# A change to a kernel

A Trainium2 kernel in raw Bass. Each change is traced through the code before it is run; then its result is given, and at the end why.

## The inputs

From the reference program:

~~~python
D_MODEL = 1024
BATCH = 1
SEQ = 256
DEPTH = 2
GRID_W = 64
CHUNK = 128
EPS = 1e-6
MIX_WIDTH = D_MODEL
RET_HEADS = 8
RET_DH = (MIX_WIDTH // 2) // RET_HEADS
RET_WIDTH = RET_HEADS * RET_DH
ROPE_BASE = 10000.0
NA_HEADS = 8
NA_DH = (MIX_WIDTH // 2) // NA_HEADS
NA_WIDTH = NA_HEADS * NA_DH
NA_WIN_R = 8
NA_WIN_C = 16
NA_QBLK = 16
AB_IN_DIM = 4 * RET_WIDTH + 3 * NA_WIDTH
SSD_INNER = 2 * D_MODEL
SSD_HEADDIM = 64
SSD_HEADS = SSD_INNER // SSD_HEADDIM
SSD_GROUPS = 4
SSD_HPG = SSD_HEADS // SSD_GROUPS
SSD_STATE = 128
SSD_CONV = 5
SSD_XBC = SSD_INNER + 2 * SSD_GROUPS * SSD_STATE
SSD_IN_DIM = SSD_INNER + SSD_XBC + 2 * SSD_HEADS
FFN_DIM = 2816
FFN_CONV = 3
N_EVEN = (DEPTH + 1) // 2
N_ODD = DEPTH // 2
DEPTH_2 = 1
HEAD_DIM = 64
MOBA_HEADS = 8
NSA_HEADS = 8
NSA_GROUPS = 2
NSA_HPG = NSA_HEADS // NSA_GROUPS
N_HEADS_TOTAL = MOBA_HEADS + NSA_HEADS
MOBA_WIDTH = MOBA_HEADS * HEAD_DIM
NSA_WIDTH = NSA_HEADS * HEAD_DIM
NSA_KV_WIDTH = NSA_GROUPS * HEAD_DIM
def setup_inputs(seed=0):
    out = dict(first_inputs(seed))
    for name, value in second_inputs(seed + 1).items():
        if name != "x":
            out[name + "_2"] = value
    return out
def setup_inputs(seed=0):
    import zlib
    import numpy as np
    out = dict(_drawn_inputs(seed))
    spreads = {}
    factors = {'c_conv_b': 3.436,
     'norm_w_2': 5.67,
     'q_norm_a_2': 8.0,
     'k_norm_a_2': 8.0,
     'q_norm_b_2': 8.0,
     'k_norm_cmp_2': 8.0,
     'k_norm_sel_2': 8.0,
     'k_norm_win_2': 8.0,
     'cmp_pos_k_2': 8.0,
     'cmp_w1_k_2': 4.325,
     'cmp_w2_k_2': 4.534,
     'cmp_pos_v_2': 8.0,
     'rel_bias_2': 3.754}
    for name, (base, spread) in spreads.items():
        noise = np.random.default_rng([zlib.crc32(name.encode()), seed]).standard_normal(out[name].shape)
        drawn = base * np.exp(spread * noise) if base else spread * noise
        out[name] = jnp.asarray(drawn.astype(out[name].dtype))
    for name, factor in factors.items():
        out[name] = (out[name] * factor).astype(out[name].dtype)
    return out
~~~

## The kernel

This version passes the check below. Parts that the changes do not touch are left out, as marked.

~~~python
from contextlib import ExitStack
import numpy as np
import concourse.bass as bass
from concourse import mybir
ALU = mybir.AluOpType
ACT = mybir.ActivationFunctionType
F32 = mybir.dt.float32
F32R = mybir.dt.float32r
AXX = mybir.AxisListType.X
P = 128
S = 256
NT = S // P
D = 1024
KD = D // P
EPS = 1e-6
NEG = -1e30
DH = 64
NH = 8
FF = 2816
FI = FF // 256
# ... lines 21 to 25 left out
GW = 64
NRAW, NHI, NLO = 4, 3, 3
SLOT = 2048
# ... lines 29 to 37 left out
    def done(self, family, key=0, by=1):
        s = self.sem(family)
        self.count[family] += by
        assert (family, key) not in self.marks or by == 16, (family, key)
        self.marks[(family, key)] = self.count[family]
        return s, by
    def at(self, family, key=0):
        s = self.sem(family)
        if self.known is None:
            return s, max(1, self.marks.get((family, key), 1))
        return s, self.known[(family, key)]
def bc(ap, axis, n):
    a = ap.unsqueeze(axis)
    shape = list(a.shape)
    shape[axis] = n
    return a.to_broadcast(shape)
def shape_constants():
    i = np.arange(P)
    ident = np.eye(P)
# ... lines 57 to 67 left out
    kc = np.arange(GW)
    c0 = np.clip(qc - 8, 0, GW - 16)[:, None]
    nm = np.where((kc[None] >= c0) & (kc[None] < c0 + 16), 0.0, NEG)
# ... lines 71 to 77 left out
    at, n = {}, 0
    for name, a in parts:
        at[name] = (n, n + a.shape[1])
        n += a.shape[1]
    table = np.concatenate([a.astype(np.float32) for _, a in parts], 1)
    pfb = np.concatenate([pf, pb], 1).astype(np.float32)
# ... lines 84 to 89 left out
    negs = np.tile(np.where(dd >= 0, 0.0, NEG)[None, :], (16, 1)).astype(np.float32)
    return at, table, pfb, onehot, negs
CONST_AT, CONST_TABLE, CONST_PFB, CONST_ONEHOT, CONST_NEGS = shape_constants()
NCONST = CONST_TABLE.shape[1]
# ... lines 94 to 101 stand in the diff
    rows.append(("ssdn", r(I["c_norm_g"][0])))
# ... lines 103 to 112 left out
def build(nc, I, out, known):
    ctx = ExitStack()
    with ctx:
        C = Counts(nc, ctx, known)
        done, at = C.done, C.at
        def sb(name, shape, dt=F32):
            return ctx.enter_context(nc.sbuf_tensor(name, shape, dt))
        PS = ctx.enter_context(nc.psum_tensor("PS", [P, 8, 512], F32))
        x = sb("x", [P, NT, D])
        hn = sb("hn", [P, NT, D])
# ... lines 123 to 126 left out
        raw = [sb(f"raw{i}", [P, SLOT]) for i in range(NRAW)]
        whi = [sb(f"whi{i}", [P, SLOT], F32R) for i in range(NHI)]
        wlo = [sb(f"wlo{i}", [P, SLOT], F32R) for i in range(NLO)]
        gpost = sb("gpost", [P, D])
        cst = sb("cst", [P, NCONST])
        rows = vector_rows(I)
        col_at, n = {}, 0
        for name, ap in rows:
# ... lines 135 to 137 left out
            col_at[name] = n
# ... lines 139 to 148 stand in the diff
        ident = cc("ident")
        def col(name, j=0):
            c = col_at[name] + j
            return cols[:, c:c + 1]
        slots, slot_no = [], {}
        def add(name, parts, width):
# ... lines 155 to 203 left out
        for n, nm in enumerate(("kc", "vc")):
# ... lines 205 to 211 left out
        for nm in ("k", "v"):
# ... lines 213 to 215 left out
        for n in range(2):
            tm(("GA", n), w2, GM + 512 * n)
            tm(("GB", n), w2, GM + D + 512 * n)
            wide((("YA", n), 0), I["w_branch_a_2"][0], 0, 512 * n, 4, 512)
# ... lines 220 to 225 stand in the diff
            if len(shape) == 2:
                v = v.rearrange("p (a b) -> p a b", a=shape[0])
            elif len(shape) == 3:
                v = v.rearrange("p (a b c) -> p a b c", a=shape[0], b=shape[1])
            return v
# ... lines 231 to 234 left out
        pfb = view(10240, 2, 512)
# ... lines 236 to 239 left out
        brow = A[:, 14516:14532]
        zt = [view(1024 * i, NT, 512) for i in range(2)]
        xs = [view(2048 + 1024 * i, NT, 512) for i in range(2)]
# ... lines 243 to 248 left out
        cvb = view(10496, 6, S)
# ... lines 250 to 256 stand in the diff
        vsw = view(7168, NT, 2, P)
# ... lines 258 to 265 left out
        kcm = view(13696, 2, P)
# ... lines 267 to 287 stand in the diff
        toe = nc.dram_tensor("t5_rows", [16, P, 384], F32, kind="Internal").ap()
        narep = nc.dram_tensor("na_rows", [NH, GW, 465], F32, kind="Internal").ap()
# ... lines 290 to 299 stand in the diff
                        .then_inc(*done(f"w_raw{n % NRAW}", n, 16))
            sp.wait_ge(*at("x", (5, NT - 1)))
            sp.dma_start(out[0].rearrange("(t p) d -> p t d", p=P), x[:, :, :]).then_inc(*done("stored", 0, 16))
            sp.wait_ge(*at("stored", 0))
# ... lines 304 to 309 stand in the diff
                nc.gpsimd.tensor_tensor(wlo[n % NLO][:, 0:width], raw[n % NRAW][:, 0:width],
                                        whi[n % NHI][:, 0:width].bitcast(F32), ALU.subtract)\
                    .then_inc(*done("w_lo", n))
        @block.tensor
        def _(pe):
            mm = nc.tensor.matmul
            def three(o, wh, wl, ah, al, first, last, moving_w):
                if moving_w:
                    mm(o, ah, wh, start=first, stop=False)
                    mm(o, ah, wl, start=False, stop=False)
                    return mm(o, al, wh, start=False, stop=last)
# ... lines 321 to 359 stand in the diff
            def to_T(name, src, nk, b0):
                for k in range(nk):
                    for t in range(NT):
                        i = tr(PS[:, b0 + k // 2, (k % 2) * S + t * P:(k % 2) * S + (t + 1) * P],
                               src[:, t, k * P:(k + 1) * P], ident)
# ... lines 365 to 374 stand in the diff
                for i in range(FI + 1):
# ... lines 376 to 402 stand in the diff
            pe.wait_ge(*read(("rk", 1)))
            slot_fm(("nq", 0), 2)
            slot_fm(("nq", 1), 3)
            pe.wait_ge(*at("rT", ("rq", 1)))
            pe.wait_ge(*at("rT", ("rk", 1)))
# ... lines 408 to 480 left out
            pe.wait_ge(*read(("nv", 1)))
            pe.wait_ge(*read(("nk", 1)))
            pe.wait_ge(*at("gn_c", 1))
            attention("na", [operands(h, nqT, nkT, h // 2, lambda c, h=h: nv[:, c, h * DH:(h + 1) * DH], False)
                             for h in range(NH)], lambda i: None)
# ... lines 486 to 498 stand in the diff
            i.then_inc(*done("cums"))
# ... lines 500 to 512 stand in the diff
                    slot_fm((("bc", g), 0), 0)
            def ssd(g):
# ... lines 515 to 518 left out
                else:
                    pe.wait_ge(*at("T_lo", (("y", g - 1), 3)))
# ... lines 521 to 568 left out
                if g == SG - 1:
# ... lines 570 to 576 stand in the diff
            out_proj("mo1", 8, lambda k: (8 + k) % 16)
# ... lines 578 to 584 stand in the diff
                if a >= 2:
                    pe.wait_ge(*at("hT", (a - 2, 1)))
                to_T(nm, hn[:, :, 512 * (a % 2):512 * (a % 2) + 512], 4, 4 + 2 * (a % 2))
            pe.wait_ge(*read(("qa", 1)))
# ... lines 589 to 598 left out
            pe.wait_ge(*read(("vc", 0)))
            slot_tm(("gb", 0), 0, 0, True, True, 24, 8)
            head_T("ksv", 3)
            pe.wait_ge(*read(("gb", 1)))
# ... lines 603 to 605 left out
            for a, nm in enumerate("kv"):
# ... lines 607 to 613 stand in the diff
                            c, kk = k * 256 + m * P, 8 * j + k
# ... lines 615 to 618 left out
                    i.then_inc(*done("w_used", n))
# ... lines 620 to 648 left out
            def g_blocks(n):
                for a, nm in enumerate(("GA", "GB")):
                    if n == 0:
                        pe.wait_ge(*read((("za", "zb")[a], 1)))
                    else:
                        pe.wait_ge(*read(((nm, n - 1), 1)))
                    block_tm((nm, n), 2 * a)
# ... lines 656 to 662 stand in the diff
                               for h in range(NH)], lambda i: None)
# ... lines 664 to 670 left out
            pe.wait_ge(*at("T_lo", ("y2", KD - 1)))
            y_blocks(0)
            g_blocks(1)
# ... lines 674 to 681 stand in the diff
            def high(upto):
                while nxt[0] <= min(upto, NS - 1):
                    n = nxt[0]
                    parts, width = slots[n]
                    act.wait_ge(*at(f"w_raw{n % NRAW}", n))
                    if n >= NHI:
                        act.wait_ge(*at("w_used", n - NHI))
                    act.activation(whi[n % NHI][:, 0:width], raw[n % NRAW][:, 0:width], ACT.Copy)\
                        .then_inc(*done("w_hi", n))
                    nxt[0] += 1
            def used(name):
                n = slot_no[name]
                high(n + 2)
                act.wait_ge(*at("w_used", n))
                high(n + 3)
            def sqrt_of(key, o, i, width):
                act.activation(o, i, ACT.Sqrt, scale=1.0 / width, bias=eps[0:o.shape[0], 0:1]).then_inc(*done("root", key))
            def T_hi(name, nk, kt0, b0, gains):
                for k in range(nk):
                    if k % 2 == 0:
                        act.wait_ge(*at("turned", (name, k + 1)))
                    src = PS[:, b0 + k // 2, (k % 2) * S:(k % 2 + 1) * S]
                    g = gains(k)
# ... lines 705 to 721 stand in the diff
            def ffn(l):
                for i in range(FI + 1):
                    if i < FI:
                        for q in range(4):
# ... lines 726 to 730 left out
                            act.activation(fac[i % 2][:, q, :],
                                           PS[:, 2 * (i % 2) + q // 2, (q % 2) * S:(q % 2 + 1) * S], ACT.Identity,
                                           scale=col(f"fw{l}1", j), bias=col(f"fb{l}", j)).then_inc(*done("f_ctr", (l, i, q)))
# ... lines 734 to 736 left out
                        if i >= 2:
                            act.wait_ge(*at("w_used", slot_no[("D", l, i - 2)]))
# ... lines 739 to 768 stand in the diff
                act.activation(spx[:, 1, 0:n], spx[:, 0, 0:n], ACT.Abs).then_inc(*done("sp_abs", key))
                act.wait_ge(*at("sp_abs", key))
                act.activation(spx[:, 2, 0:n], spx[:, 1, 0:n], ACT.Exp, scale=-1.0).then_inc(*done("sp_exp", key))
# ... lines 772 to 779 stand in the diff
                        i = act.activation(dst[:, t, :], PS[:, b0 + t, :], func, scale=scale)
# ... lines 781 to 840 left out
                        e.then_inc(*done("a_pt", (tag, j)))
# ... lines 842 to 852 stand in the diff
                act.dma_start(dtt[:, 4 + r, 0:w], I[nm].rearrange("a b c -> a (b c)").to_broadcast([P, w]))\
                    .then_inc(*done("load_ssd", 0, 16))
            act.dma_start(dtt[:, 6, 0:32], I["c_d_skip"].to_broadcast([P, 32])).then_inc(*done("load_ssd", 0, 16))
# ... lines 856 to 907 left out
            for j in range(5):
# ... lines 909 to 919 stand in the diff
                    src = bass.AP(toe.tensor, (NH * k + h) * P * 384 + 127, [[383, P], [1, S]])
# ... lines 921 to 948 left out
            head_norm("qb", 2)
# ... lines 950 to 956 stand in the diff
            used(("gb", 0))
# ... lines 958 to 977 left out
            act.activation(cpt[:, :, :], PS[:, 5, 0:S].rearrange("p (a b) -> p a b", a=2), ACT.Copy).then_inc(*done("c_pte"))
# ... lines 979 to 983 left out
            def g_evac(n):
# ... lines 985 to 991 stand in the diff
            high(slot_no[(("YB", 0), 0)] + 2)
# ... lines 993 to 997 left out
        def _(dve):
            tt, ts, stt3 = nc.vector.tensor_tensor, nc.vector.tensor_scalar, nc.vector.scalar_tensor_tensor
            lk = lambda ins: link(dve, "dve", ins)
            def T_lo(name, nk, kt0, b0, gains):
                for k in range(nk):
                    if k % 2 == 0:
                        dve.wait_ge(*at("T_hi", (name, k + 1)))
                    src = PS[:, b0 + k // 2, (k % 2) * S:(k % 2 + 1) * S]
                    g = gains(k)
                    stt3(out=Tl[:, kt0 + k, :], in0=src, scalar=1.0 if g is None else g,
                         in1=Th[:, kt0 + k, :].bitcast(F32), op0=ALU.mult, op1=ALU.subtract)\
# ... lines 1009 to 1035 stand in the diff
                return stt3(out=dst[:, a:a + n], in0=src[:, b:b + n], scalar=ws, in1=dst[:, a:a + n], op0=ALU.mult, op1=ALU.add)
            def ffn(l):
                for i in range(FI):
# ... lines 1039 to 1053 left out
                    tt(fpr[p][:, :, :], fac[p][:, 0:2, :], fac[p][:, 2:4, :], ALU.mult).then_inc(*done("f_prod", (l, i)))
                    dve.wait_ge(*at("f_ahi", (l, i)))
# ... lines 1056 to 1061 stand in the diff
                ts(w(3), w(2), 1.0, None, ALU.add).then_inc(*done("sp_u", key))
# ... lines 1063 to 1068 left out
                lk(tt(w(7), w(7), w(4), ALU.mult))
# ... lines 1070 to 1088 stand in the diff
            softplus("ret", 16, lg)
            lk(ts(lg, lg, -1.0, None, ALU.mult))
            def rope(nm, a, b0):
                dve.wait_ge(*at("w_used", slot_no[(nm, 1)]))
                for t in range(NT):
# ... lines 1094 to 1098 left out
                    for hf in range(2):
                        sn = bc(cc("sin")[:, DH * t + 32 * hf:DH * t + 32 * hf + 32], 1, NH)
                        i = tt(h3(tmp)[:, :, 32 * hf:32 * hf + 32], h3(src)[:, :, 32 * (1 - hf):32 * (1 - hf) + 32], sn, ALU.mult)
# ... lines 1102 to 1107 stand in the diff
            def decay(h):
# ... lines 1109 to 1149 left out
            def attention(tag, n, bias, causal, write):
# ... lines 1151 to 1156 left out
                for i in range(n + 2):
                    if i < n:
# ... lines 1159 to 1161 left out
                        for t in range(NT):
                            nk = P if causal and t == 0 else S
                            o = nc.vector.tensor_tensor_reduce(
                                out=sc[i % 2][:, t, 0:nk], in0=PS[:, 4 + i % 2, t * S:t * S + nk], in1=bias(i, t),
                                scale=1.0, scalar=-3e38, op0=ALU.add, op1=ALU.max,
                                accum_out=st[:, 64 + 2 * (i % 4) + t:65 + 2 * (i % 4) + t])
# ... lines 1168 to 1173 left out
            def na_write(j, rc, o):
# ... lines 1175 to 1184 stand in the diff
            for t in range(NT):
# ... lines 1186 to 1192 stand in the diff
                .then_inc(*done("la"))
            dve.wait_ge(*at("la"))
            def ssd_conv(g, j):
# ... lines 1196 to 1198 left out
                for k in (0, 1, 3, 4):
                    for m in range(2):
                        i = taps(cvb[:, 2 * j + m, :], PS[:, b, m * S:(m + 1) * S], col(f"cw{k}", ch(m)), k - 2)
# ... lines 1202 to 1209 stand in the diff
                c, r, hf = u // 4, (u // 2) % 2, u % 2
# ... lines 1211 to 1215 left out
            def ssd(g):
# ... lines 1217 to 1270 left out
                dve.wait_ge(*at("root", ("s", g)))
# ... lines 1272 to 1276 left out
            for j in range(3):
# ... lines 1278 to 1287 stand in the diff
                    dve.wait_ge(*at("q_sq", (nm, t)))
                    i = nc.vector.tensor_reduce(st[:, 104 + 8 * t:112 + 8 * t], h3(sqb[:, t, :]), AXX, ALU.add)
                i.then_inc(*done("q_ss", nm))
                dve.wait_ge(*at("root", ("q", nm)))
                lk(nc.vector.reciprocal(st[:, 136:152], st[:, 120:136]))
                if a >= 2:
                    dve.wait_ge(*at("turned", (("qa", "ka")[a - 2], 3)))
# ... lines 1295 to 1308 left out
            def windows(a, b):
# ... lines 1310 to 1317 left out
                i.then_inc(*done("read_v", (("kc", "vc")[a], 0)))
                dve.wait_ge(*read((("kc", "vc")[a], 0)))
            dve.wait_ge(*at("w_used", slot_no[("vc", 0)]))
# ... lines 1321 to 1327 stand in the diff
                    .then_inc(*done("x_lo", a))
# ... lines 1329 to 1388 left out
            for n in range(2):
                for a, nm in enumerate(("YA", "YB")):
                    dve.wait_ge(*read(((("GA", "GB")[a], n), 1)))
                    dve.wait_ge(*at("w_used", slot_no[((nm, n), 0)]))
# ... lines 1393 to 1405 stand in the diff
                for hf in range(2):
# ... lines 1407 to 1434 left out
~~~

## The check

Each version is built for the chip and then run in the instruction-level simulator with its race detector on. The run must end, and the outputs must be finite and agree with the reference within bounds. A version can fail by a data race, a semaphore race, a deadlock, NaN or inf, wrong values, a read of memory that it has not written, or a refusal by the build. The simulator fills memory that was never written with NaN and refuses most reads of bytes that still belong to an earlier tile.

## Change 1, to the kernel above

~~~diff
--- before.py
+++ after.py
@@ -94,8 +94,8 @@
 def vector_rows(I):
     r = lambda ap: ap.rearrange("(k p) -> k p", p=P)
     rows = []
+    rows.append(("mix1", r(I["norm_mix_pre"][1])))
     for l in range(2):
-        rows.append((f"mix{l}", r(I["norm_mix_pre"][l])))
         rows.append((f"ffn{l}", r(I["norm_ffn_pre"][l])))
     rows.append(("sec", r(I["norm_w_2"][0])))
     rows.append(("gn", r(I["ab_ret_gn_g"][0])))
@@ -139,10 +139,12 @@
             n += k
         NR = -(-(n + 1) // P)
         qn = NR * P
-        cols = sb("cols", [P, NR * P + 8])
+        cols = sb("cols", [P, NR * P + 16])
+        col_at["mix0"] = NR * P + 8
         st = sb("st", [P, 160])
         eps = sb("eps", [P, 1])
-        A = sb("arena", [P, 15000])
+        sqj = sb("sqj", [P, 512])
+        A = sb("arena", [P, 14800])
         def cc(name):
             a, b = CONST_AT[name]
             return cst[:, a:b]
@@ -220,6 +222,7 @@
             wide((("YB", n), 0), I["w_branch_b_2"][0], 0, 512 * n, 4, 512)
         dn("fo", I["w_out_2"][0], 4)
         NS = len(slots)
+        by_vector = {slot_no[("D", l, i)] for l in range(2) for i in range(FI)}
         def view(a, *shape):
             n = int(np.prod(shape))
             v = A[:, a:a + n]
@@ -250,7 +253,6 @@
         qk = view(12032, 2, NT, P)
         stt = view(12544, 2, 512)
         dtt = view(13568, 12, 64)
-        ssx = view(14336, 0 or 1, 512)
         qaT, kaT, qbT = (view(1024 * i, 4, S) for i in range(3))
         va, za, zb = (view(3072 + 1024 * i, NT, 512) for i in range(3))
         kswT = view(6144, 4, S)
@@ -267,21 +269,24 @@
         kcT = view(13952, 32)
         w2c = view(13984, 2, 2, DH)
         gb = view(14240, NT, 24)
-        cpr = view(14300, NT, P)
-        cpt = view(14560, NT, P)
+        cpr = view(14288, NT, P)
+        cpt = view(14544, NT, P)
         sg = [view(1024 * i, NT, 512) for i in range(2)]
         fac = [view(1024 * i, 4, S) for i in range(2)]
         fpr = [view(2048 + 512 * i, 2, S) for i in range(2)]
-        rowb = view(0, NR + 1, P)
-        oneh = A[0:32, 1024:1408]
-        negs = A[0:16, 1408:1792]
-        relb = A[0:32, 1792:1808]
+        rowb = view(6144, NR + 1, P)
+        rowm = A[0:8, 7040:7168]
+        oneh = A[0:32, 7168:7552]
+        negs = A[0:16, 7552:7936]
+        relb = A[0:32, 7936:7952]
         t5r = A[0:16, 13600:13984]
         chain = {}
         def link(eng, name, ins):
             chain[name] = chain.get(name, 0) + 1
             ins.then_inc(*done(name + "_chain", chain[name]))
             eng.wait_ge(*at(name + "_chain", chain[name]))
+        def low(n):
+            return at("w_lo_v" if n in by_vector else "w_lo", n)
         def read(key):
             by_scalar = known is None or ("read_a", key) in known
             return at("read_a" if by_scalar else "read_v", key)
@@ -290,10 +295,28 @@
         block = ctx.enter_context(nc.Block())
         @block.sync
         def _(sp):
-            sp.dma_start(x[:, :, :], I["x"][0].rearrange("(t p) d -> p t d", p=P)).then_inc(*done("load_x", 0, 16))
+            def set_up_loads():
+                sp.dma_start(cst[:, P:NCONST], I["const_table"][:, P:NCONST]).then_inc(*done("load_cst", 0, 16))
+                sp.wait_ge(*at("rows_clear"))
+                for name, ap in rows:
+                    c = col_at[name]
+                    sp.dma_start(rowb[c % P:c % P + ap.shape[0], c // P, :], ap).then_inc(*done("load_rows", 0, 16))
+                for j, nm in enumerate(("q_norm_a_2", "k_norm_a_2", "q_norm_b_2", "k_norm_sel_2", "k_norm_win_2", "k_norm_cmp_2")):
+                    sp.dma_start(rowb[j:j + 1, NR, :].rearrange("p (r d) -> p r d", r=2),
+                                 bc(I[nm], 1, 2)).then_inc(*done("load_rows", 0, 16))
+                sp.dma_start(oneh, I["const_onehot"]).then_inc(*done("load_t5", 0, 16))
+                sp.dma_start(negs, I["const_negs"]).then_inc(*done("load_t5", 0, 16))
+                sp.dma_start(relb, I["rel_bias_2"]).then_inc(*done("load_t5", 0, 16))
+                sp.dma_start(brow, I["ab_ret_decay_logit"].rearrange("a b c -> a (b c)").to_broadcast([P, 16]))\
+                    .then_inc(*done("load_dl", 0, 16))
+                sp.dma_start(narep, bc(I["ab_na_rpb"][0].rearrange("h a b -> h (a b)"), 1, GW)).then_inc(*done("na_rows", 0, 16))
+            for t in range(NT):
+                sp.dma_start(x[:, t, :], I["x"][0, t * P:(t + 1) * P]).then_inc(*done(f"load_x{t}", 0, 16))
             for n, (parts, width) in enumerate(slots):
+                if n == NRAW:
+                    set_up_loads()
                 if n >= NRAW:
-                    sp.wait_ge(*at("w_lo", n - NRAW))
+                    sp.wait_ge(*low(n - NRAW))
                 for (nk, nc_, a, b), src in parts:
                     dst = raw[n % NRAW][:, 0:nk * nc_].rearrange("p (k c) -> p k c", k=nk)[:, :, a:b]
                     sp.dma_start(dst, src.rearrange("(k p) c -> p k c", p=P))\
@@ -304,6 +327,8 @@
         @block.gpsimd
         def _(pool):
             for n, (parts, width) in enumerate(slots):
+                if n in by_vector:
+                    continue
                 pool.wait_ge(*at("w_hi", n))
                 if n >= NLO:
                     pool.wait_ge(*at("w_used", n - NLO))
@@ -321,39 +346,44 @@
                 mm(o, wh, ah, start=first, stop=False)
                 mm(o, wh, al, start=False, stop=False)
                 return mm(o, wl, ah, start=False, stop=last)
-            def slot_tm(name, b0, kt0, first, last, ncol=512, nk=4):
+            def slot_tm(name, b0, kt0, first, last, ncol=512, nk=4, fresh=None):
                 n = slot_no[name]
-                pe.wait_ge(*at("w_lo", n))
+                pe.wait_ge(*low(n))
                 h, l = whi[n % NHI], wlo[n % NLO]
                 for k in range(nk):
+                    if fresh:
+                        pe.wait_ge(*at("T_lo", (fresh, kt0 % KD + k)))
                     for t in range(NT):
                         i = three(PS[:, b0 + t, 0:ncol], h[:, k * ncol:(k + 1) * ncol], l[:, k * ncol:(k + 1) * ncol],
                                   Th[:, kt0 + k, t * P:(t + 1) * P], Tl[:, kt0 + k, t * P:(t + 1) * P],
                                   first and k == 0, last and k == nk - 1, True)
                 i.then_inc(*done("w_used", n))
-            def block_tm(name, b0):
-                slot_tm((name, 0), b0, 0, True, False)
-                slot_tm((name, 1), b0, 4, False, True)
-            def slot_fm(name, b):
+            def block_tm(name, b0, fresh=None):
+                slot_tm((name, 0), b0, 0, True, False, fresh=fresh)
+                slot_tm((name, 1), b0, 4, False, True, fresh=fresh)
+            def slot_fm(name, b, fresh=None):
                 n = slot_no[name]
-                pe.wait_ge(*at("w_lo", n))
+                pe.wait_ge(*low(n))
                 h, l = whi[n % NHI], wlo[n % NLO]
                 for m in range(2):
                     for k in range(KD):
+                        if fresh and m == 0:
+                            pe.wait_ge(*at("T_lo", (fresh, k)))
                         c = k * 256 + m * P
                         i = three(PS[:, b, m * S:(m + 1) * S], h[:, c:c + P], l[:, c:c + P], Th[:, k, :], Tl[:, k, :],
                                   k == 0, k == KD - 1, False)
                 i.then_inc(*done("w_used", n))
             def slot_dn(name, ah, al, first, last):
                 n = slot_no[name]
-                pe.wait_ge(*at("w_lo", n))
+                pe.wait_ge(*low(n))
                 h, l = whi[n % NHI], wlo[n % NLO]
-                for k in range(2):
-                    for t in range(NT):
-                        for hf in range(2):
-                            c = k * D + hf * 512
-                            i = three(PS[:, 4 + 2 * t + hf, :], h[:, c:c + 512], l[:, c:c + 512], ah(k, t), al(k, t),
-                                      first and k == 0, last and k == 1, True)
+                for k, t in ((0, 0), (1, 0), (0, 1), (1, 1)) if last else ((0, 0), (0, 1), (1, 0), (1, 1)):
+                    for hf in range(2):
+                        c = k * D + hf * 512
+                        i = three(PS[:, 4 + 2 * t + hf, :], h[:, c:c + 512], l[:, c:c + 512], ah(k, t), al(k, t),
+                                  first and k == 0, last and k == 1, True)
+                    if last and (k, t) == (1, 0):
+                        i.then_inc(*done("sum_0", n))
                 i.then_inc(*done("w_used", n))
             def tr(o, src, idn):
                 return nc.tensor.transpose(o, src, idn)
@@ -365,10 +395,11 @@
                     i.then_inc(*done("turned", (name, k)))
             def norm_T(l):
                 pe.wait_ge(*at("n_hn", (l, NT - 1)))
-                to_T(("n", l), hn, KD, 0)
-                pe.wait_ge(*at("T_lo", (("n", l), KD - 1)))
-            def out_proj(name, n, kt_of):
+                to_T(("n", l), hn, KD, 4)
+            def out_proj(name, n, kt_of, fresh=None):
                 for j in range(n):
+                    if fresh:
+                        pe.wait_ge(*at("T_lo", (fresh, 2 * j + 1)))
                     slot_dn((name, j), lambda k, t: Th[:, kt_of(2 * j + k), t * P:(t + 1) * P],
                             lambda k, t: Tl[:, kt_of(2 * j + k), t * P:(t + 1) * P], j == 0, j == n - 1)
             def ffn(l):
@@ -376,27 +407,33 @@
                     if i < FI:
                         if i >= 2:
                             pe.wait_ge(*at("f_conv", (l, i - 2)))
-                        slot_fm(("G", l, i), 2 * (i % 2))
+                        slot_fm(("G", l, i), 2 * (i % 2), ("n", 2 * l + 1) if i == 0 else None)
+                        if i == 0:
+                            pe.wait_ge(*at("T_lo", (("n", 2 * l + 1), KD - 1)))
                         slot_fm(("V", l, i), 2 * (i % 2) + 1)
                     if i >= 1:
                         pe.wait_ge(*at("f_alo", (l, i - 1)))
                         p = (i - 1) % 2
                         slot_dn(("D", l, i - 1), lambda k, t: aTh[:, p, k, t * P:(t + 1) * P],
                                 lambda k, t: aTl[:, p, k, t * P:(t + 1) * P], i == 1, i == FI)
-            pe.wait_ge(*at("load_cst"))
+            pe.wait_ge(*at("load_ident"))
+            pe.wait_ge(*at("load_mix0"))
+            tr(PS[:, 0, 0:8], rowm, ident[0:8, 0:8]).then_inc(*done("mix0_T"))
+            norm_T(0)
+            pe.wait_ge(*at("mix0_col"))
+            block_tm("rq", 0, ("n", 0))
             pe.wait_ge(*at("load_rows"))
             for r in range(NR):
-                i = tr(PS[:, r // 4, (r % 4) * P:(r % 4 + 1) * P], rowb[:, r, :], ident)
-            i = tr(PS[:, 3, 0:8], rowb[0:8, NR, :], ident[0:8, 0:8])
+                i = tr(PS[:, 4 + r // 4, (r % 4) * P:(r % 4 + 1) * P], rowb[:, r, :], ident)
+            i = tr(PS[:, 6, 0:8], rowb[0:8, NR, :], ident[0:8, 0:8])
             pe.wait_ge(*at("load_t5"))
-            mm(PS[0:16, 2, 0:384], relb, oneh, start=True, stop=True).then_inc(*done("set_up"))
-            pe.wait_ge(*at("t5_sum"))
-            pe.wait_ge(*at("cols"))
-            norm_T(0)
-            block_tm("rq", 0)
+            mm(PS[0:16, 7, 0:384], relb, oneh, start=True, stop=True).then_inc(*done("set_up"))
             block_tm("rk", 2)
+            pe.wait_ge(*at("load_cst"))
             pe.wait_ge(*read(("rq", 1)))
             block_tm("rv", 0)
+            pe.wait_ge(*at("cols_act"))
+            pe.wait_ge(*at("cols"))
             for a, nm in enumerate(("rq", "rk")):
                 pe.wait_ge(*at("rope", (nm, 1)))
                 to_T(nm, rqk[a], 4, 4 + 2 * a)
@@ -486,13 +523,11 @@
             pe.wait_ge(*at("y0"))
             pe.wait_ge(*at("a_o", ("na", NH - 1)))
             to_T("y0", hn, KD, 0)
-            pe.wait_ge(*at("T_lo", ("y0", KD - 1)))
-            out_proj("mo0", 4, lambda k: 8 + k)
+            out_proj("mo0", 4, lambda k: 8 + k, "y0")
             norm_T(1)
             ffn(0)
             norm_T(2)
-            pe.wait_ge(*at("T_lo", (("n", 2), KD - 1)))
-            slot_tm(("dt", 0), 0, 0, True, True, 64, 8)
+            slot_tm(("dt", 0), 0, 0, True, True, 64, 8, fresh=("n", 2))
             pe.wait_ge(*at("la"))
             for j, (m, c, dr) in enumerate((("gt", 0, 0), ("lt", 1, 1), ("le", 1, 0), ("ge", 0, 1))):
                 i = mm(PS[:, 4, 32 * j:32 * j + 32], cc(m), dtt[:, 2 + c, 32 * dr:32 * dr + 32], start=True, stop=True)
@@ -500,13 +535,13 @@
             def ssd_slot(g, j):
                 if j == 0:
                     if g >= 1:
-                        pe.wait_ge(*read((("bc", g - 1), 0)))
+                        pe.wait_ge(*at("c_cnv", (g - 1, 2)))
                     slot_tm((("z", g), 0), 0, 0, True, False)
                 elif j == 1:
                     slot_tm((("z", g), 1), 0, 4, False, True)
                 elif j in (2, 3):
                     if g >= 1:
-                        pe.wait_ge(*read((("xs", g - 1), j - 2)))
+                        pe.wait_ge(*at("c_cnv", (g - 1, j - 2)))
                     slot_fm((("xs", g), j - 2), j)
                 else:
                     pe.wait_ge(*read((("z", g), 1)))
@@ -570,7 +605,7 @@
                     pe.wait_ge(*at("T_lo", (("y", g), 3)))
             for j in range(5):
                 if j == 0:
-                    pe.wait_ge(*at("dt_in"))
+                    pe.wait_ge(*at("sp_x", "ssd"))
                 ssd_slot(0, j)
             for g in range(SG):
                 ssd(g)
@@ -578,7 +613,7 @@
             norm_T(3)
             ffn(1)
             norm_T(4)
-            block_tm("qa", 0)
+            block_tm("qa", 0, ("n", 4))
             block_tm("ka", 2)
             def head_T(nm, a):
                 pe.wait_ge(*read((nm, 1)))
@@ -607,7 +642,7 @@
                 pe.wait_ge(*at("x_lo", a))
                 for j in range(2):
                     n = slot_no[("w1" + nm, j)]
-                    pe.wait_ge(*at("w_lo", n))
+                    pe.wait_ge(*low(n))
                     h, l = whi[n % NHI], wlo[n % NLO]
                     for m in range(2):
                         for k in range(8):
@@ -656,7 +691,7 @@
             def y_blocks(n):
                 for a, nm in enumerate(("YA", "YB")):
                     if n:
-                        pe.wait_ge(*at("mrg", (n - 1, a)))
+                        pe.wait_ge(*at("mrg_p", (n - 1, a)))
                     slot_tm(((nm, n), 0), 4 + 2 * a, 8 + 4 * a, True, True)
             pe.wait_ge(*read(("va", 1)))
             attention("moba", [operands(h, qaT, kaT, h // 2, lambda c, h=h: va[:, c, h * DH:(h + 1) * DH], True)
@@ -674,8 +709,7 @@
             y_blocks(1)
             pe.wait_ge(*at("mrg", (1, 1)))
             to_T("mrg", hn, KD, 0)
-            pe.wait_ge(*at("T_lo", ("mrg", KD - 1)))
-            out_proj("fo", 4, lambda k: k)
+            out_proj("fo", 4, lambda k: k, "mrg")
         @block.scalar
         def _(act):
             nxt = [0]
@@ -705,17 +739,37 @@
                     act.activation(Th[:, kt0 + k, :], src, ACT.Identity, scale=1.0 if g is None else g)\
                         .then_inc(*done("T_hi", (name, k)))
             def norm(l, gain):
-                act.wait_ge(*at("n_ss", l))
-                sqrt_of(("n", l), st[:, 2:4], st[:, 0:2], D)
-                T_hi(("n", l), KD, 0, 0, lambda k: col(gain, k))
-            def post(l, last, vec):
-                used(last)
-                for j in range(4):
-                    i = act.activation(hn[:, j // 2, (j % 2) * 512:(j % 2 + 1) * 512], PS[:, 4 + j, :], ACT.Square,
-                                       accum_out=st[:, 4 + j:5 + j])
-                i.then_inc(*done("p_ss", l))
-                act.wait_ge(*at("p_sum", l))
-                sqrt_of(("p", l), st[:, 10:12], st[:, 8:10], D)
+                for t in range(NT):
+                    if l:
+                        act.wait_ge(*at("x", (l - 1, t)))
+                    else:
+                        act.wait_ge(*at("eps"))
+                        act.wait_ge(*at(f"load_x{t}"))
+                    act.activation(hn[:, t, :], x[:, t, :], ACT.Square, accum_out=st[:, t:t + 1]).then_inc(*done("n_ss", (l, t)))
+                    act.wait_ge(*at("n_ss", (l, t)))
+                    sqrt_of(("n", l, t), st[:, 2 + t:3 + t], st[:, t:t + 1], D)
+                if l == 0:
+                    act.wait_ge(*at("mix0_T"))
+                    act.activation(cols[:, col_at["mix0"]:col_at["mix0"] + 8], PS[:, 0, 0:8], ACT.Copy)\
+                        .then_inc(*done("mix0_col"))
+                    high(0)
+                    act.wait_ge(*at("mix0_col"))
+                T_hi(("n", l), KD, 0, 4, lambda k: col(gain, k))
+            def post(l, last):
+                n = slot_no[last]
+                high(n + 2)
+                act.activation(st[:, 157:158], eps[:, 0:1], ACT.Sqrt)
+                for t in range(NT):
+                    act.wait_ge(*at(("sum_0", "w_used")[t], n))
+                    for hf in range(2):
+                        b = 4 + 2 * t + hf
+                        if (t, hf) != (0, 0):
+                            act.wait_ge(*at("p_ss", (l, (0, 0, 1)[2 * t + hf - 1], (0, 1, 0)[2 * t + hf - 1])))
+                        act.activation(sqj[:, :], PS[:, b, :], ACT.Square, accum_out=st[:, b:b + 1])\
+                            .then_inc(*done("p_ss", (l, t, hf)))
+                    act.wait_ge(*at("p_sum", (l, t)))
+                    sqrt_of(("p", l, t), st[:, 10 + t:11 + t], st[:, 8 + t:9 + t], D)
+                high(n + 3)
             def load_gpost(l):
                 src = (I["norm_mix_post"], I["norm_ffn_post"])[l % 2][l // 2:l // 2 + 1, :]
                 act.dma_start(gpost[:, :], src.to_broadcast([P, D])).then_inc(*done("load_gpost", l, 16))
@@ -739,30 +793,17 @@
                         act.wait_ge(*at("f_prod", (l, i)))
                         act.activation(aTh[:, i % 2, :, :], fpr[i % 2][:, :, :], ACT.Copy).then_inc(*done("f_ahi", (l, i)))
                         high(slot_no[("V", l, i)] + 3)
-            act.wait_ge(*at("rows_clear"))
-            act.dma_start(cst[:, :], I["const_table"]).then_inc(*done("load_cst", 0, 16))
-            for name, ap in rows:
-                c = col_at[name]
-                act.dma_start(rowb[c % P:c % P + ap.shape[0], c // P, :], ap).then_inc(*done("load_rows", 0, 16))
-            for j, nm in enumerate(("q_norm_a_2", "k_norm_a_2", "q_norm_b_2", "k_norm_sel_2", "k_norm_win_2", "k_norm_cmp_2")):
-                act.dma_start(rowb[j:j + 1, NR, :].rearrange("p (r d) -> p r d", r=2),
-                              bc(I[nm], 1, 2)).then_inc(*done("load_rows", 0, 16))
-            act.dma_start(oneh, I["const_onehot"]).then_inc(*done("load_t5", 0, 16))
-            act.dma_start(negs, I["const_negs"]).then_inc(*done("load_t5", 0, 16))
-            act.dma_start(relb, I["rel_bias_2"]).then_inc(*done("load_t5", 0, 16))
-            act.dma_start(brow, I["ab_ret_decay_logit"].rearrange("a b c -> a (b c)").to_broadcast([P, 16]))\
-                .then_inc(*done("load_dl", 0, 16))
-            act.dma_start(narep, bc(I["ab_na_rpb"][0].rearrange("h a b -> h (a b)"), 1, GW)).then_inc(*done("na_rows", 0, 16))
-            load_gpost(0)
-            act.wait_ge(*at("set_up"))
-            act.wait_ge(*at("eps"))
-            for b in range((NR + 3) // 4):
-                n = min(4, NR - 4 * b) * P
-                i = act.activation(cols[:, 512 * b:512 * b + n], PS[:, b, 0:n], ACT.Copy)
-            i.then_inc(*done("cols_act"))
-            act.wait_ge(*at("t5_sum"))
-            act.dma_start(toe, bc(t5r, 1, P)).then_inc(*done("t5_out", 0, 16))
-            act.dma_start(pfb[:, :, :], I["const_pfb"].rearrange("p (a b) -> p a b", a=2)).then_inc(*done("load_pfb", 0, 16))
+            act.dma_start(cst[:, 0:P], I["const_table"][:, 0:P]).then_inc(*done("load_ident", 0, 16))
+            act.dma_start(rowm, I["norm_mix_pre"][0].rearrange("(k p) -> k p", p=P)).then_inc(*done("load_mix0", 0, 16))
+            def set_up():
+                act.wait_ge(*at("set_up"))
+                for b in range((NR + 3) // 4):
+                    n = min(4, NR - 4 * b) * P
+                    i = act.activation(cols[:, 512 * b:512 * b + n], PS[:, 4 + b, 0:n], ACT.Copy)
+                i.then_inc(*done("cols_act"))
+                act.wait_ge(*at("t5_sum"))
+                act.dma_start(toe, bc(t5r, 1, P)).then_inc(*done("t5_out", 0, 16))
+                act.dma_start(pfb[:, :, :], I["const_pfb"].rearrange("p (a b) -> p a b", a=2)).then_inc(*done("load_pfb", 0, 16))
             def softplus(key, neg, n):
                 spx = spxs[key]
                 act.wait_ge(*at("sp_x", key))
@@ -772,8 +813,11 @@
                 act.wait_ge(*at("sp_u", key))
                 act.activation(spx[:, 4, 0:n], spx[:, 3, 0:n], ACT.Ln).then_inc(*done("sp_ln", key))
             norm(0, "mix0")
+            high(3)
+            load_gpost(0)
+            high(slot_no[("rk", 0)] + 1)
+            set_up()
             softplus("ret", True, 16)
-            high(2)
             def copy_block(nm, dst, b0, scale=1.0, func=ACT.Copy):
                 for t in range(NT):
                     if func == ACT.Copy:
@@ -842,11 +886,11 @@
             high(slot_no[("rg", 1)] + 3)
             attention("na", NH, False)
             T_hi("y0", KD, 8, 0, lambda k: col("gn", k) if k < 4 else None)
-            post(0, ("mo0", 3), 0)
+            post(0, ("mo0", 3))
             norm(1, "ffn0")
             load_gpost(1)
             ffn(0)
-            post(1, ("D", 0, FI - 1), 1)
+            post(1, ("D", 0, FI - 1))
             norm(2, "mix1")
             load_gpost(2)
             for r, (nm, w) in enumerate((("c_dt_bias", 64), ("c_a_log", 64))):
@@ -909,11 +953,11 @@
                 ssd_evac(0, j)
             for g in range(SG):
                 ssd(g)
-            post(2, ("mo1", 7), 2)
+            post(2, ("mo1", 7))
             norm(3, "ffn1")
             load_gpost(3)
             ffn(1)
-            post(3, ("D", 1, FI - 1), 3)
+            post(3, ("D", 1, FI - 1))
             norm(4, "sec")
             def load_tb(k):
                 for h in range(NH):
@@ -950,7 +994,7 @@
             used(("vc", 0))
             head_T("qb", 2, qbT, (qn + 7, qn + 7))
             for a in range(2):
-                act.wait_ge(*at("x_c", a))
+                act.wait_ge(*read((("kc", "vc")[a], 0)))
                 act.activation(Th[:, 8 + 2 * a:10 + 2 * a, :].rearrange("p a (b c) -> p (a b) c", c=32), XC[a][:, :, :],
                                ACT.Copy).then_inc(*done("x_hi", a))
             head_norm("ksv", 2)
@@ -985,7 +1029,7 @@
                 for a, nm in enumerate(("GA", "GB")):
                     used(((nm, n), 1))
                     if n:
-                        act.wait_ge(*at("mrg", (n - 1, a)))
+                        act.wait_ge(*(at("mrg_p", (n - 1, 0)) if a == 0 else at("mrg", (n - 1, 1))))
                     copy_block((nm, n), sg[a], 2 * a, func=ACT.Sigmoid)
             g_evac(0)
             T_hi("y2", KD, 8, 4, lambda k: None)
@@ -1009,27 +1053,23 @@
                         .then_inc(*done("T_lo", (name, k)))
             def norm(l, gain):
                 for t in range(NT):
-                    i = nc.vector.tensor_tensor_reduce(out=hn[:, t, :], in0=x[:, t, :], in1=x[:, t, :], scale=1.0,
-                                                       scalar=0.0, op0=ALU.mult, op1=ALU.add, accum_out=st[:, t:t + 1])
-                i.then_inc(*done("n_ss", l))
-                dve.wait_ge(*at("root", ("n", l)))
-                lk(nc.vector.reciprocal(st[:, 0:2], st[:, 2:4]))
-                for t in range(NT):
+                    dve.wait_ge(*at("root", ("n", l, t)))
+                    lk(nc.vector.reciprocal(st[:, t:t + 1], st[:, 2 + t:3 + t]))
                     ts(hn[:, t, :], x[:, t, :], st[:, t:t + 1], None, ALU.mult).then_inc(*done("n_hn", (l, t)))
-                T_lo(("n", l), KD, 0, 0, lambda k: col(gain, k))
-            def post(l):
-                dve.wait_ge(*at("p_ss", l))
-                tt(st[:, 8:10], st[:, 4:8:2], st[:, 5:8:2], ALU.add).then_inc(*done("p_sum", l))
-                dve.wait_ge(*at("root", ("p", l)))
-                lk(nc.vector.reciprocal(st[:, 8:10], st[:, 10:12]))
+                T_lo(("n", l), KD, 0, 4, lambda k: col(gain, k))
+            def post(l, last):
                 dve.wait_ge(*at("load_gpost", l))
                 for t in range(NT):
-                    for hf in range(2):
-                        i = stt3(out=hn[:, t, hf * 512:(hf + 1) * 512], in0=PS[:, 4 + 2 * t + hf, :], scalar=st[:, 8 + t:9 + t],
-                                 in1=gpost[:, hf * 512:(hf + 1) * 512], op0=ALU.mult, op1=ALU.mult)
-                lk(i)
-                for t in range(NT):
-                    lk(tt(x[:, t, :], x[:, t, :], hn[:, t, :], ALU.add))
+                    b, m = 4 + 2 * t, hn[:, t, :]
+                    dve.wait_ge(*at("p_ss", (l, t, 0)))
+                    tt(m[:, 0:512], PS[:, b, :], gpost[:, 0:512], ALU.mult)
+                    dve.wait_ge(*at("p_ss", (l, t, 1)))
+                    tt(st[:, 8 + t:9 + t], st[:, b:b + 1], st[:, b + 1:b + 2], ALU.add).then_inc(*done("p_sum", (l, t)))
+                    lk(tt(m[:, 512:D], PS[:, b + 1, :], gpost[:, 512:D], ALU.mult))
+                    dve.wait_ge(*at("root", ("p", l, t)))
+                    lk(nc.vector.reciprocal(st[:, 14 + t:15 + t], st[:, 10 + t:11 + t]))
+                    stt3(out=x[:, t, :], in0=m, scalar=st[:, 14 + t:15 + t], in1=x[:, t, :], op0=ALU.mult, op1=ALU.add)\
+                        .then_inc(*done("x", (l, t)))
             def taps(dst, src, ws, shift):
                 n = S - abs(shift)
                 a, b = (-shift, 0) if shift < 0 else (0, shift)
@@ -1056,6 +1096,11 @@
                     if i >= 2:
                         dve.wait_ge(*at("w_used", slot_no[("D", l, i - 2)]))
                     tt(aTl[:, p, :, :], fpr[p][:, :, :], aTh[:, p, :, :].bitcast(F32), ALU.subtract).then_inc(*done("f_alo", (l, i)))
+                    n = slot_no[("D", l, i)]
+                    dve.wait_ge(*at("w_hi", n))
+                    dve.wait_ge(*at("w_used", n - NLO))
+                    tt(wlo[n % NLO][:, :], raw[n % NRAW][:, :], whi[n % NHI][:, :].bitcast(F32), ALU.subtract)\
+                        .then_inc(*done("w_lo_v", n))
             def softplus(key, n, dst):
                 w = lambda k: spxs[key][:, k, 0:n]
                 dve.wait_ge(*at("sp_exp", key))
@@ -1070,19 +1115,17 @@
                 lk(tt(w(7), w(7), w(6), ALU.add))
                 lk(tt(w(7), w(7), w(2), ALU.mult))
                 lk(stt3(out=dst, in0=w(0), scalar=0.0, in1=w(7), op0=ALU.max, op1=ALU.add))
+            nc.vector.memset(st[:, :], 0.0)
             nc.vector.memset(eps[:, :], EPS).then_inc(*done("eps"))
             nc.vector.memset(rowb[:, :, :], 0.0).then_inc(*done("rows_clear"))
+            dve.wait_ge(*at("eps"))
+            for t in range(NT):
+                dve.wait_ge(*at(f"load_x{t}"))
+            norm(0, "mix0")
             dve.wait_ge(*at("set_up"))
-            lk(nc.vector.tensor_copy(cols[:, qn:qn + 6], PS[:, 3, 0:6]))
-            lk(ts(cols[:, qn + 6:qn + 8], cols[:, qn:qn + 3:2], DH ** -0.5, None, ALU.mult))
-            dve.wait_ge(*at("load_t5"))
-            tt(t5r, PS[0:16, 2, 0:384], negs, ALU.add).then_inc(*done("t5_sum"))
-            dve.wait_ge(*at("cols_act"))
-            dve.wait_ge(*at("t5_sum"))
-            nc.vector.memset(st[:, :], 0.0).then_inc(*done("cols"))
-            dve.wait_ge(*at("cols"))
-            dve.wait_ge(*at("load_x"))
-            norm(0, "mix0")
+            lk(nc.vector.tensor_copy(cols[:, qn:qn + 6], PS[:, 6, 0:6]))
+            tt(t5r, PS[0:16, 7, 0:384], negs, ALU.add).then_inc(*done("t5_sum"))
+            ts(cols[:, qn + 6:qn + 8], cols[:, qn:qn + 3:2], DH ** -0.5, None, ALU.mult).then_inc(*done("cols"))
             dve.wait_ge(*at("load_dl"))
             ts(spxs["ret"][:, 0, 0:16], brow, -1.0, None, ALU.mult).then_inc(*done("sp_x", "ret"))
             dve.wait_ge(*at("sp_x", "ret"))
@@ -1102,6 +1145,7 @@
                     i.then_inc(*done("read_v", (nm, t)))
                     dve.wait_ge(*read((nm, t)))
                     tt(o, o, tmp, ALU.add).then_inc(*done("rope", (nm, t)))
+            dve.wait_ge(*at("load_cst"))
             rope("rq", 0, 0)
             rope("rk", 1, 2)
             dve.wait_ge(*at("load_pfb"))
@@ -1175,10 +1219,10 @@
                 return tt(hn[:, :, 512 + DH * j:512 + DH * (j + 1)], o, bc(rc, 2, DH), ALU.mult)
             attention("na", NH, lambda i, t: nabias[:, i, 128 - 128 * t:384 - 128 * t], False, na_write)
             T_lo("y0", KD, 8, 0, lambda k: col("gn", k) if k < 4 else None)
-            post(0)
+            post(0, ("mo0", 3))
             norm(1, "ffn0")
             ffn(0)
-            post(1)
+            post(1, ("D", 0, FI - 1))
             norm(2, "mix1")
             dve.wait_ge(*at("load_ssd"))
             dve.wait_ge(*at("w_used", slot_no[("dt", 0)]))
@@ -1186,7 +1230,6 @@
                 i = tt(spxs["ssd"][:, 0, 64 * t:64 * t + 64], PS[:, t, 0:64], dtt[:, 4, :], ALU.add)
             i.then_inc(*done("sp_x", "ssd"))
             dve.wait_ge(*at("sp_x", "ssd"))
-            nc.vector.memset(ssx[:, 0, 0:1], 0.0).then_inc(*done("dt_in"))
             softplus("ssd", 128, dtt[:, 0:2, :].rearrange("p a b -> p (a b)"))
             dve.wait_ge(*at("ssd_a"))
             stt3(out=dtt[:, 2:4, :], in0=dtt[:, 0:2, :], scalar=-1.0, in1=bc(dtt[:, 5, :], 1, 2), op0=ALU.mult, op1=ALU.mult)\
@@ -1202,8 +1245,6 @@
                     if k < 4:
                         lk(i)
                 i.then_inc(*done("c_cnv", (g, j)))
-                dve.wait_ge(*at("c_cnv", (g, j)))
-                nc.vector.memset(ssx[:, 0, 1:2], 0.0).then_inc(*done("read_v", ((("xs", "xs", "bc")[j], g), (0, 1, 0)[j])))
             def hb(v, n=8):
                 return v.rearrange("p (h d) -> p h d", h=n)
             def decay_rows(g, u):
@@ -1278,10 +1319,10 @@
                 ssd_conv(0, j)
             for g in range(SG):
                 ssd(g)
-            post(2)
+            post(2, ("mo1", 7))
             norm(3, "ffn1")
             ffn(1)
-            post(3)
+            post(3, ("D", 1, FI - 1))
             norm(4, "sec")
             def head_norm(nm, a, b0):
                 for t in range(NT):
@@ -1321,7 +1362,6 @@
             windows(0, 0)
             windows(1, 1)
             for a in range(2):
-                nc.vector.memset(st[:, 152 + a:153 + a], 0.0).then_inc(*done("x_c", a))
                 dve.wait_ge(*at("x_hi", a))
                 tt(Tl[:, 8 + 2 * a:10 + 2 * a, :].rearrange("p a (b c) -> p (a b) c", c=32), XC[a][:, :, :],
                    Th[:, 8 + 2 * a:10 + 2 * a, :].rearrange("p a (b c) -> p (a b) c", c=32).bitcast(F32), ALU.subtract)\
@@ -1393,13 +1433,13 @@
                     for t in range(NT):
                         o = hn[:, t, 512 * n:512 * n + 512]
                         i = tt(o if a == 0 else sg[1][:, t, :], sg[a][:, t, :], PS[:, 4 + 2 * a + t, :], ALU.mult)
-                    lk(i)
+                    i.then_inc(*done("mrg_p", (n, a)))
                     if a == 1:
+                        dve.wait_ge(*at("mrg_p", (n, 1)))
                         for t in range(NT):
                             o = hn[:, t, 512 * n:512 * n + 512]
                             i = tt(o, o, sg[1][:, t, :], ALU.add)
-                        lk(i)
-                    nc.vector.memset(st[:, 154:155], 0.0).then_inc(*done("mrg", (n, a)))
+                        i.then_inc(*done("mrg", (n, 1)))
             T_lo("mrg", KD, 0, 0, lambda k: None)
             dve.wait_ge(*at("w_used", slot_no[("fo", 3)]))
             for t in range(NT):
~~~

### Trace

1. Hunks in order.
- `rows` loses `mix0`. Its gain moves to `cols[:, NR*P+8:NR*P+16]`. `sqj` is added, and the arena shrinks to 14800 columns.
- `by_vector` names the `D` slots. `ssx` goes, and `cpr`, `cpt`, `rowb`, `oneh`, `negs` and `relb` move. `low(n)` picks `w_lo` or `w_lo_v`.
- SP takes the set-up loads after slot 3 and loads `x` per tile. Pool skips `D` slots.
- PE gains `fresh` waits, a reordered last `slot_dn` with `sum_0`, norm transposes in banks 4-7, and set-up work after `rq`.
- ACT and DVE get per-tile `norm` and `post`. The `D` low parts go to DVE.
- Memset signals (`dt_in`, `x_c`, the read marks of `xs`/`bc`, `mrg`) become direct ones (`sp_x`, `read`, `c_cnv`, `mrg_p`).

2. Arena bounds. `cpt` is 14544+256 = 14800, exactly the end; `gb` ends at 14288 where `cpr` starts; `cpr` ends at 14544; `brow` ends at 14532. `rowb` starts at 6144 and holds (NR+1)*128 columns. Does it meet `rowm` at 7040? Only if NR is 7 or more. The row list is partly left out; a count from the shapes (52 columns of norms, two rows of 16, six rows of 24, eight of 44, none crossing a 128 boundary) gives NR = 6, so `rowb` ends at 7040. `rowm` ends at 7168 where `oneh` starts, and `relb` ends at 7952. They fit. SBUF grows by 2048+32-800 = 1280 bytes per partition; the total cannot be formed.

3. Start-up order. SP loads x0, x1, slots 0-3 and `cst[:, P:NCONST]`, waits `rows_clear`, loads the rest, then slot 4 waits `low(0)`.
- DVE clears `st`, sets `eps`, clears `rowb`. ACT waits `eps` before its first accumulator write to `st`; the `st` memset precedes `eps` in the strict FIFO.
- PE waits `load_ident` and `load_mix0` and writes PS bank 0. ACT copies it to `mix0_col`, and `block_tm("rq", 0, ...)` writes bank 0 only after `mix0_col`.
- T_hi reads the gain after `act.wait_ge(*at("mix0_col"))`; T_lo follows T_hi.
- That `ident` occupies columns 0:128 of the table is in left-out lines.

4. Can start-up hang? PE's first `rq` slot needs `low(0)`, which needs `high(0)`; that stands before T_hi, and T_hi needs only `turned`. Slot 1 needs `high(3)`, which itself waits `w_used` 0; PE gives that after T_lo 0..3. PE then needs `load_rows` and `load_t5`, whose loads wait only for `rows_clear`. `set_up` frees ACT and DVE. `rk` needs slots 2 and 3 if the slot order follows PE's, and `high(3)` already ran. `read(("rq", 1))` needs rope, which needs softplus, `load_cst` and `w_used` of `rq`; none waits on `rv`. No cycle.

5. Set-up banks. Row transposes go to banks 4 and 5, head norms to 6, T5 to 7. T(n,0) used 4-7, but slot 1 of `rq` has waited T_lo 4..7. ACT reads 4-5 and DVE 6-7 after `set_up`; PE reuses 4-7 only after `cols_act` and `cols`. `t5_sum` precedes `cols` in DVE's FIFO, so bank 7 is covered. DVE lost its `load_t5` wait; does `negs` arrive first? PE waited for all `load_t5` before `set_up`, so yes. DVE's lost `cols_act` wait is replaced by T_hi of later names, which ACT issues after the copy.

6. norm for l >= 1. ACT waits `x (l-1, t)`, squares into `hn[t]`, roots; DVE waits that root, takes the reciprocal into `st[:, t]` through `lk`, writes `hn[t]`. PE waits `n_hn (l, 1)`, then writes banks 4-7, whose sums DVE finished reading before `x`. T_lo starts on a bank after T_hi of both of its halves. `fresh` waits cover k = 0..7 for `rq`, `G` at i = 0, `dt` and `qa`; `V` also waits T_lo 7. Those products write banks 0-3 while 4-7 drain, so no bank is shared; `D` reaches 4-7 later.

7. post. The last `slot_dn` runs (0,0),(1,0),(0,1),(1,1); after (1,0) with hf = 1, banks 4 and 5 are complete and `sum_0` rises. ACT squares bank 4 then 5; DVE reads bank 4 after `p_ss (l,0,0)` while ACT is on 5, then 5 after `p_ss (l,0,1)`; PE is then on 6 and 7. The Trainium skill's PSUM page calls two engines on one bank and quadrant a collision, even two reads; these waits keep the pairs apart. `sqj` reuse waits on the previous square: index 1 gives (0,1), index 2 gives (1,0). `lk` covers both halves of `m`. `st[:, 14+t]` is a new column whose other users, if any, are left out. `load_gpost(l)` follows norm(l)'s wait on `x (l-1, 1)`, so no reader of `gpost` remains.

8. `D` low parts on DVE. Slots in PE's order read D_{i-1}, G_{i+1}, V_{i+1}, D_i; the builder of that list is left out. DVE waits `w_hi` of D_i and `w_used` of n-3 = D_{i-1}, whose `f_alo` and `w_lo_v` came from its previous trip.
- First trip: G0 V0 G1 V1 D0, n-3 = V0, and ACT's `high(V0 + 3)` reaches D0.
- Middle trip: `high(V_i + 3)` stops at V_{i+1}, one short of D_i. Could ACT wait for DVE's next trip first? If the left-out lines in `ffn` call `used` on G_{i+1}, its `high(n+2)` reaches D_i before any product of i+1 is needed. Those lines are not printed; nothing printed makes a cycle.
- Last: D_10 is V_10+2, inside `high(V_10 + 3)`, and n-3 = G_10 is used.

ACT overwrites `whi` only after `w_used`, and PE waited `low`, so DVE's read is finished. SP reuses `raw` after `low(n - 4)`. All 2048 columns are processed; the `D` operands reach 2*1024.

9. Do the two low-part semaphores mix? Pool alone raises `w_lo`, DVE alone `w_lo_v`; each count follows its own engine's order. Every printed PE and SP wait goes through `low`.

10. Removed signals. `c_cnv (g,j)` is on the last tap, the same point the old read mark followed; `sp_x` "ssd" is on the last read of banks 0 and 1. `read` of `kc`/`vc` marks the last instruction printed in `windows`. `mrg_p (n,a)` is on the last read of banks 4+2a; ACT rewrites `sg[0]` after `mrg_p (0,0)` and `sg[1]` after `mrg (0,1)`, which follows the add. PE's `to_T("mrg")` waits `mrg (1,1)`. No printed line still asks for a dropped mark.

11. `out_proj` with `fresh` waits T_lo 2j+1 before using 2j and 2j+1. For `y0` and `mrg` the drains are banks 0-3, the products 4-7. Banks 4-7 were released before T_lo began: DVE's attention and `na_write` precede it in order, and `mrg (1,1)` covers the other.

12. No step ends in a fault. The riskiest new access is DVE's write of `wlo` for `D` slots; it is closed by `dve.wait_ge(*at("w_used", n - NLO))` and PE's `low(n)`. The residual doubt is a hang in the feed-forward loop, which depends on unprinted `high` calls. A pass is forecast.

Verdict before the run: it passes the check (chance of passing: 75 in 100).

### Result

The version passed the check.

## Why change 1 passed

A near version failed with a data race:

~~~text
PsumBankConflict: PSUM bank conflict (core 0): PE WRITE(PS) and the earlier DVE READ(PS) both use PSUM bank 0, partitions 0-31, and nothing orders them: the earlier instruction is DVE instruction #9 and engine PE is only synchronized with DVE instructions through #8.
[cut]
~~~

From that version to this one:

~~~diff
--- before.py
+++ after.py
@@ -396,5 +396,5 @@
             def norm_T(l):
                 pe.wait_ge(*at("n_hn", (l, NT - 1)))
-                to_T(("n", l), hn, KD, 0)
+                to_T(("n", l), hn, KD, 4)
             def out_proj(name, n, kt_of, fresh=None):
                 for j in range(n):
@@ -419,6 +419,7 @@
             pe.wait_ge(*at("load_ident"))
             pe.wait_ge(*at("load_mix0"))
-            tr(PS[:, 7, 0:8], rowm, ident[0:8, 0:8]).then_inc(*done("mix0_T"))
+            tr(PS[:, 0, 0:8], rowm, ident[0:8, 0:8]).then_inc(*done("mix0_T"))
             norm_T(0)
+            pe.wait_ge(*at("mix0_col"))
             block_tm("rq", 0, ("n", 0))
             pe.wait_ge(*at("load_rows"))
@@ -427,7 +428,7 @@
             i = tr(PS[:, 6, 0:8], rowb[0:8, NR, :], ident[0:8, 0:8])
             pe.wait_ge(*at("load_t5"))
-            pe.wait_ge(*at("mix0_col"))
             mm(PS[0:16, 7, 0:384], relb, oneh, start=True, stop=True).then_inc(*done("set_up"))
             block_tm("rk", 2)
+            pe.wait_ge(*at("load_cst"))
             pe.wait_ge(*read(("rq", 1)))
             block_tm("rv", 0)
@@ -750,9 +751,9 @@
                 if l == 0:
                     act.wait_ge(*at("mix0_T"))
-                    act.activation(cols[:, col_at["mix0"]:col_at["mix0"] + 8], PS[:, 7, 0:8], ACT.Copy)\
+                    act.activation(cols[:, col_at["mix0"]:col_at["mix0"] + 8], PS[:, 0, 0:8], ACT.Copy)\
                         .then_inc(*done("mix0_col"))
                     high(0)
                     act.wait_ge(*at("mix0_col"))
-                T_hi(("n", l), KD, 0, 0, lambda k: col(gain, k))
+                T_hi(("n", l), KD, 0, 4, lambda k: col(gain, k))
             def post(l, last):
                 n = slot_no[last]
@@ -1056,5 +1057,5 @@
                     lk(nc.vector.reciprocal(st[:, t:t + 1], st[:, 2 + t:3 + t]))
                     ts(hn[:, t, :], x[:, t, :], st[:, t:t + 1], None, ALU.mult).then_inc(*done("n_hn", (l, t)))
-                T_lo(("n", l), KD, 0, 0, lambda k: col(gain, k))
+                T_lo(("n", l), KD, 0, 4, lambda k: col(gain, k))
             def post(l, last):
                 dve.wait_ge(*at("load_gpost", l))
@@ -1145,4 +1146,5 @@
                     dve.wait_ge(*read((nm, t)))
                     tt(o, o, tmp, ALU.add).then_inc(*done("rope", (nm, t)))
+            dve.wait_ge(*at("load_cst"))
             rope("rq", 0, 0)
             rope("rk", 1, 2)
~~~

The easiest place to break is the first `rq` product. With `fresh`, PE waits only for `T_lo` of `k = 0` and then starts a matmul into `PS[:, 0, 0:512]`. A drain bank holds two turned tiles, because `src = PS[:, b0 + k // 2, ...]`, so `T_lo` of `k = 1` still reads the same bank as `k = 0`. What keeps this right is `to_T(("n", l), hn, KD, 4)`, with base 4 in ACT's `T_hi` and DVE's `T_lo`: the drain sits in banks 4-7 while `rq` accumulates in banks 0 and 1.

The near version had base 0 in all three. Its message names DVE #9 on bank 0, with PE synchronized through #8. Counting DVE's printed instructions from one: three memsets, reciprocal and scale for each of two tiles (#4-#7), `T_lo` 0 as #8, `T_lo` 1 as #9. The pair is therefore likely the first `rq` matmul and the `k = 1` read; the message does not quote the lines.

The rule that decides it is in the message and in the Trainium skill's PSUM page, which agree: two engines must not touch one bank and quadrant unordered. Before change 1, `norm_T` waited for `T_lo` of `KD - 1` first, so base 0 was safe there.

On a chip. No chip run of this version is shown, and a pass in the simulator leaves that open.

The trace in hindsight. The forecast was right. Step 6 decided it: "products write banks 0-3 while 4-7 drain, so no bank is shared". That is exactly the separation the near version lacked. 

Steps 2 (NR), 3 (`ident` columns), 4 (slot order), 5 (the later `T_hi` order), 7 (other users of `st[:, 14+t]`) and 8 (slot list and `high` calls) leaned partly on left-out lines. The pass settles step 8's open hang in the feed-forward loop and the space total of step 2, for this checker.

To carry over. When a wait for a whole transposed drain is split into one wait per tile, check how many tiles share a PSUM bank, and that the consumer's output banks are disjoint from the banks still being drained.
